# A change to a kernel

A Trainium2 kernel in Tile. Each change is traced through the code before it is run; then its result is given, and at the end why.

## The inputs

From the reference program:

~~~python
D_MODEL = 1024
BATCH = 1
SEQ = 256
DEPTH = 2
N_BRANCH = 4
HEAD_DIM = 64
BRANCH_WIDTH = D_MODEL // N_BRANCH
N_HEADS = BRANCH_WIDTH // HEAD_DIM
NORM_EPS = 1e-6
RW_DECAY_LORA = 64
RW_AAA_LORA = 64
RW_GATE_LORA = 128
RW_DECAY_SCALE = 0.606531
RW_LN_EPS = 64e-5
SB_BLOCK = 128
RET_CHUNK = 128
RET_GN_EPS = 1e-5
ROPE_BASE = 10000.0
CONV_WIDTH = 31
CONV_LN_EPS = 1e-5
D_FF = 2816
N_EXPERTS = 8
TOP_K = 2
D_FF_EXPERT = 1408
MOE_BLOCK = 256
RW_IN = 3 * BRANCH_WIDTH + RW_DECAY_LORA + RW_AAA_LORA + RW_GATE_LORA
SB_IN = 3 * BRANCH_WIDTH
RET_IN = 4 * BRANCH_WIDTH
CONV_IN = 2 * BRANCH_WIDTH
N_IN = RW_IN + SB_IN + RET_IN + CONV_IN
MIX_SPLITS = [RW_IN, RW_IN + SB_IN, RW_IN + SB_IN + RET_IN]
RW_SPLITS = [BRANCH_WIDTH, 2 * BRANCH_WIDTH, 3 * BRANCH_WIDTH,
             3 * BRANCH_WIDTH + RW_DECAY_LORA, 3 * BRANCH_WIDTH + RW_DECAY_LORA + RW_AAA_LORA]
N_A_LAYERS = DEPTH // 2
N_B_LAYERS = DEPTH - N_A_LAYERS
LRU_WIDTH = D_MODEL
LRU_HEADS = 8
def setup_inputs(seed=0):
    out = dict(first_inputs(seed))
    for name, value in second_inputs(seed + 1).items():
        if name != "x":
            out[name + "_2"] = value
    return out
def setup_inputs(seed=0):
    import zlib
    import numpy as np
    out = dict(_drawn_inputs(seed))
    spreads = {}
    factors = {'rw_k_k': 3.069,
     'rw_ln_b': 8.0,
     'conv_b': 4.878,
     'conv_ln_b': 8.0,
     'a_norm_2': 5.052,
     'a_gate_b_2': 8.0,
     'kv_norm_2': 8.0,
     'k_norm_2': 8.0,
     'cmp_pos_2': 28.139,
     'cmp_b1_2': 51.428,
     'cmp_b2_2': 37.368,
     'b_norm_2': 8.0,
     'b_gate_b_2': 64.0,
     'q_norm_2': 8.0,
     'f_norm_2': 3.169}
    for name, (base, spread) in spreads.items():
        noise = np.random.default_rng([zlib.crc32(name.encode()), seed]).standard_normal(out[name].shape)
        drawn = base * np.exp(spread * noise) if base else spread * noise
        out[name] = __import__('jax').numpy.asarray(drawn.astype(out[name].dtype))
    for name, factor in factors.items():
        out[name] = (out[name] * factor).astype(out[name].dtype)
    return out
~~~

## The kernel

This version passes the check below. Parts that the changes do not touch are left out, as marked.

~~~python
from contextlib import ExitStack, nullcontext
import numpy as np
import concourse.bass as bass
import concourse.tile as tile
from concourse import mybir
F32 = mybir.dt.float32
F32R = mybir.dt.float32r
BF16 = mybir.dt.bfloat16
I32 = mybir.dt.int32
U8 = mybir.dt.uint8
AF = mybir.ActivationFunctionType
ALU = mybir.AluOpType
AX = mybir.AxisListType
PSUM = bass.MemoryType.PSUM
RAW, NHL, SUB, MORE = 3, 3, 1024, 6
OFF = 2000
DEEP = dict(mix0=1, mix1=1)
HOW = dict(rec="00000000001010100")
SB = 4
P = 128
S = 256
D = 1024
KD = D // P
H = 4
HD = 64
C = 256
RWS = 0.606531
EPS = 1e-6
def _chunk_fm(w, cols, kgroups):
    out = []
    k = w.shape[0] // P
    wk = w.reshape(k, P, w.shape[1])
    for c in cols:
        k0 = 0
        for kg in kgroups:
            piece = wk[k0:k0 + kg][:, :, c]
            out.append(np.ascontiguousarray(piece.transpose(1, 0, 2)).reshape(P, -1))
            k0 += kg
    return out
QC = [np.arange(0, 512), np.concatenate([np.arange(512, 768), np.arange(1024, 1072)]), np.arange(768, 1024)]
def _cols(n, c):
    return [np.arange(i, min(i + c, n)) for i in range(0, n, c)]
class Pack:
    def __init__(self):
        self.parts, self.at, self.n = [], {}, 0
    def add(self, name, a):
        a = np.asarray(a, np.float32)
        self.at[name] = (self.n, a.shape[1])
        self.parts.append(a)
        self.n += a.shape[1]
    def col(self, name, v):
        v = np.asarray(v)
        self.add(name, v.reshape(-1, P).T)
    def row(self, name, v):
        v = np.asarray(v).reshape(1, -1)
        self.add(name, np.broadcast_to(v, (P, v.shape[1])))
    def array(self):
        return np.ascontiguousarray(np.concatenate(self.parts, axis=1))
def _pad_rows(w, top, total=P):
    out = np.zeros((total, w.shape[1]), np.float32)
    out[top:top + w.shape[0]] = w
    return out
# ... lines 63 to 88 left out
def masks():
    i = np.arange(P)
    c = {}
    c["sb"] = (i[:, None] < i[None, :]) & (i[:, None] // 32 == i[None, :] // 32)
    for lev in range(5):
        r, q = (i[:, None] % 32) >> lev, i[None, :32] >> lev
        c[f"mu{lev}"] = (q % 2 == 1) & (r == q - 1)
    return c
# ... lines 97 to 100 left out
    def tab(pos):
        ang = pos.astype(np.float32)[:, None] * fr[None, :]
        co, si = np.cos(ang), np.sin(ang)
        return np.concatenate([co, co], axis=1), np.concatenate([-si, si], axis=1)
# ... lines 105 to 119 left out
def mix_cols():
    rw = np.arange(1024)
    sb = 1024 + np.arange(768)
    ret = 1792 + np.arange(1024)
    cv = 2816 + np.arange(512)
    fm = [rw[:512], rw[512:], cv, ret[:512], ret[768:]]
    tm = [sb[:512], np.concatenate([sb[512:], ret[512:768]])]
    return fm, tm
def layout(inp, phases):
# ... lines 129 to 133 left out
    for l in range(2):
# ... lines 135 to 142 left out
        v.col("sbq", np.tile(g["sb_q_norm"][l], 2))
        v.col("sbk", np.tile(g["sb_k_norm"][l], 2))
# ... lines 145 to 220 left out
        pc = []
# ... lines 222 to 233 left out
class Prog:
    def __init__(self, ctx, tc, a, at, first):
        self.tc, self.nc, self.a, self.at = tc, tc.nc, a, at
        nc = self.nc
        self.cpool = ctx.enter_context(tc.tile_pool(name="cpool", bufs=1))
        self.ring = ctx.enter_context(tc.tile_pool(name="ring", bufs=1))
        self.act = ctx.enter_context(tc.tile_pool(name="act", bufs=1))
        self.pp = None
        self.ps = ctx.enter_context(tc.tile_pool(name="ps", bufs=1, space=PSUM))
        self.n = 0
        self.x = self.cpool.tile([P, KD, S], F32, name="x")
# ... lines 245 to 247 left out
        raw = self.ring.tile([P, 2048], F32, name=self.nm("raw"), tag="raw", bufs=RAW)
# ... lines 249 to 255 left out
        self.vec = self.cpool.tile([P, a["vec"].shape[1]], F32, name="vec")
        nc.scalar.dma_start(self.vec, a["vec"])
        self.cst = self.cpool.tile([P, a["cst"].shape[1]], F32, name="cst")
        self.msk = self.cpool.tile([P, a["msk"].shape[1]], U8, name="msk")
        self.pvec = None
        nc.sync.dma_start(self.cst[:, 0:2 * P], a["cst"][:, 0:2 * P])
        self.eps = {}
        for e in (1e-6, 1e-5, 64e-5):
            t = self.cpool.tile([P, 1], F32, name=f"eps{len(self.eps)}")
            nc.gpsimd.memset(t, e)
            self.eps[e] = t
        warm = self.cpool.tile([P, 1], F32, name="warm")
        nc.scalar.copy(warm, self.eps[1e-6])
    def keep_busy(self, n):
        o, any_ = self.bank("mx"), self.eps[1e-6].bitcast(BF16)[:, 0:1]
        for i in range(n):
            self.nc.tensor.matmul(o[:, :S], any_.to_broadcast([P, P]), any_.to_broadcast([P, S]), start=True, stop=True)
    def late(self):
        nc, a = self.nc, self.a
        if self.have_late:
            return
        self.have_late = True
        nc.sync.dma_start(self.cst[:, 2 * P:], a["cst"][:, 2 * P:])
        n = a["msk"].shape[1] // 2
        for i in range(2):
            m32 = self.ring.tile([P, 2048], F32, name=self.nm("raw"), tag="raw", bufs=RAW)
            nc.sync.dma_start(m32[:, 0:n], a["msk"][:, n * i:n * i + n])
            nc.gpsimd.tensor_copy(self.msk[:, n * i:n * i + n], m32[:, 0:n])
    def c(self, name):
        o, n = self.at["cst"][name]
        return self.cst[:, o:o + n]
    def v(self, name, j=None):
        vec, at = (self.vec, self.at["vec"]) if name in self.at["vec"] else self.pvec
        o, n = at[name]
        return vec[:, o:o + n] if j is None else vec[:, o + j:o + j + 1]
    def phase_vec(self, ap, at):
        t = self.t([ap.shape[1]], "pvec", 1)
        (self.nc.gpsimd if self.have_late else self.nc.sync).dma_start(t, ap)
        self.pvec = (t, self.at[at])
    def m(self, name):
        o, n = self.at["msk"][name]
        return self.msk[:, o:o + n]
    def nm(self, s):
        self.n += 1
        return f"{s}_{self.n}"
    def dbg(self, name, ap):
        if name in self.a:
            self.nc.sync.dma_start(self.a[name], ap)
    def bank(self, tag="lin"):
        return self.ps.tile([P, 512], F32, name=self.nm(tag), tag=tag, bufs=4)
    def t(self, shape, tag, bufs=2, dt=F32):
        return self.pp.tile([P] + list(shape), dt, name=self.nm(tag), tag=tag, bufs=bufs)
    def g(self, shape, tag, bufs=1, dt=F32):
        return self.act.tile([P] + list(shape), dt, name=self.nm(tag), tag=tag, bufs=bufs)
    def phase(self, name):
        prog = self
        class Phase:
            def __enter__(self):
                self.cm = prog.tc.tile_pool(name=prog.nm(name), bufs=1, reuse_waits="tile")
                prog.pp = self.cm.__enter__()
            def __exit__(self, *e):
                self.cm.__exit__(*e)
                prog.pp = None
        return Phase()
    def prefetch(self, w):
        for i in range(RAW):
            raw = self.ring.tile([P, 2048], F32, name=self.nm("raw"), tag="raw", bufs=RAW)
            self.nc.sync.dma_start(raw, w[i])
            self.ahead.append(raw)
    def piece(self, ap, k, n, lazy=False):
        nc = self.nc
        m = k * n
        raw = self.ahead.pop(0) if self.ahead and not self.own else None
        if raw is None:
            if not self.own and self.pieces % (RAW + self.more) < RAW:
                raw = self.ring.tile([P, 2048], F32, name=self.nm("raw"), tag="raw", bufs=RAW)
# ... lines 332 to 339 left out
        def part(k0):
            kc = min(per, k - k0)
            if self.parts % (NHL + self.deep) < NHL:
                hi = self.ring.tile([P, SUB], F32R, name=self.nm("whi"), tag="whi", bufs=NHL)
                lo = self.ring.tile([P, SUB], F32R, name=self.nm("wlo"), tag="wlo", bufs=NHL)
# ... lines 345 to 347 left out
            src = raw[:, k0 * n:(k0 + kc) * n]
            with self.tc.high_priority(offset=self.off):
                f = self.how.pop(0) if self.how else 0
                if first and k0 == 0:
# ... lines 352 to 417 left out
    def gained(self, d, gain, hi, lo):
        self.nc.scalar.activation(hi[:, d], self.x[:, d], AF.Copy, scale=self.v(gain, d))
        self.nc.vector.scalar_tensor_tensor(lo[:, d], self.x[:, d], self.v(gain, d), hi[:, d].bitcast(F32),
                                            op0=ALU.mult, op1=ALU.subtract)
    def squares(self, acc, gain, hi, lo, begin=None):
        nc = self.nc
        for j in range(KD // 2):
            sl = slice(2 * j, 2 * j + 2)
            if gain:
                with self.tc.high_priority(offset=2100) if j == 0 else nullcontext():
                    for d in (2 * j, 2 * j + 1):
                        self.gained(d, gain, hi, lo)
            if j == 0 and begin:
                self.begun = self.piece(*begin)
            if j == 0:
                nc.scalar.activation(acc, self.x[:, sl], AF.Square)
            else:
                sq = self.g([2, S], "nsq", 1)
                nc.scalar.activation(sq, self.x[:, sl], AF.Square)
                nc.vector.tensor_add(acc, acc, sq)
        nc.vector.tensor_add(acc[:, 0], acc[:, 0], acc[:, 1])
    def norm(self, gain, eps=EPS, want_row=True, want_col=False, begin=None):
        nc = self.nc
        if gain:
            x2 = self.x2 = self.g([KD, 2, S], "x2", 1, F32R)
            hi, lo = x2[:, :, 0], x2[:, :, 1]
        else:
            hi = lo = None
        acc = self.g([2, S], "nacc", 1)
        with self.tc.high_priority():
            self.squares(acc, gain, hi, lo, begin)
        rb = col = None
        if want_row:
            pb = self.bank("mx")
            nc.tensor.matmul(pb[:, :S], self.c("ones"), acc[:, 0], start=True, stop=True)
            rb = self.g([S], "rstd", 2)
            self.rnorm(rb, pb[:, :S], 1.0 / D, eps)
        if want_col:
            pc = self.bank("mx")
            for t in range(2):
                nc.tensor.matmul(pc[:, t:t + 1], acc[:, 0, t * P:(t + 1) * P], self.c("ones")[:, 0:1],
                                 start=True, stop=True)
            col = self.g([2], "rcol", 2)
            self.rnorm(col, pc[:, :2], 1.0 / D, eps)
        return hi, lo, rb, col
    def bc(self, ap, n, axis=1):
        return ap.unsqueeze(axis).to_broadcast([ap.shape[0], n, ap.shape[1]]) if axis == 1 else None
    def scaled(self, out, bank, rb):
        self.nc.vector.tensor_tensor(out, bank, self.bc(rb, 2), op=ALU.mult)
    def resid(self, j, bank):
        sl = slice(2 * j, 2 * j + 2)
        self.nc.vector.tensor_add(self.x[:, sl], self.x[:, sl], bank)
    def wide(self, w, first, kgroups, nf, x2, sink, tag):
        nc = self.nc
        nk = sum(kgroups)
        parts = []
        k0 = 0
        for g, kg in enumerate(kgroups):
            parts += [(k0 + a, kc, hi, lo) for a, kc, hi, lo in self.piece(w[first + g], kg, nf * P)]
# ... lines 477 to 497 left out
    def ffn(self, gain, w13, w2, between=None):
        nc = self.nc
        xhi, xlo, rb, _ = self.norm(gain)
        nff = 22
        g2 = self.t([nff, 2, S], "g2", 1, F32R)
        ghi, glo = g2[:, :, 0], g2[:, :, 1]
        tags = ("lin", "mx")
        for c in range(11):
            def sink(f, bank, c=c):
# ... lines 507 to 513 left out
                fb = self.sf
                nc.vector.tensor_tensor(fb, fb, self.bc(rb, 2), op=ALU.mult)
                if f == 1:
                    self.sa = fb
# ... lines 518 to 527 left out
            def sink(f, bank, j=j):
                for i in range(2):
                    nc.vector.tensor_add(self.x[:, 2 * j + f], self.x[:, 2 * j + f], bank[:, i])
# ... lines 531 to 536 left out
    def rows_bc(self, ap, shape):
        return ap.to_broadcast(shape)
    def transpose(self, out, in_):
        self.nc.tensor.transpose(out, in_, self.c("ident"))
    def rnorm(self, out, ps, scale, eps, shape=None):
        self.nc.scalar.activation(out, ps, AF.Sqrt, scale=scale, bias=self.eps[eps])
        self.nc.vector.reciprocal(out, out)
    def head_norm(self, y, tag, eps):
        nc = self.nc
        bufs = {"rp": 2, "s": SB}[tag]
        sq = self.t([2, S], tag, bufs)
        nc.scalar.activation(sq, y, AF.Square)
        vp = self.bank("mx").rearrange("p (f t) -> p f t", f=2)
        nc.tensor.matmul(vp, self.c("bmean"), sq, start=True, stop=True)
        rs = self.t([2, S], tag, bufs)
        self.rnorm(rs, vp, 1.0, eps)
        nc.vector.tensor_mul(y, y, rs)
    def log_exp(self):
        pin = self.tc.keep_in_program_order(self.nc.scalar.preload_act_table_set("natural_log_exp_and_others"))
        return self.tc.issue_after(pin.ins)
    def split(self, hi, lo, src):
        self.nc.scalar.copy(hi, src)
        return self.nc.vector.tensor_sub(lo, src, hi.bitcast(F32))
    def rwkv(self, l, X, y):
        nc = self.nc
        m, v, c = self.m, self.v, self.c
        T = lambda shape=(2, S), tag="rp", bufs=1, dt=F32: self.t(list(shape), tag, 2 if tag == "rp" else bufs, dt)
        CH = 2
        Xr, Xk, Xv, Xg = X
        ta = T([S], "rwta")
        nc.scalar.activation(ta[0:64], Xg[0:64, 0], AF.Tanh)
        nc.vector.tensor_copy(ta[64:128], Xg[64:128, 0])
        tg = T([S], "rwtg", 1)
        nc.scalar.activation(tg, Xg[:, 1], AF.Sigmoid)
        sw, av = T(tag="r1"), T(tag="r2")
        pbs = [self.bank("mx").rearrange("p (f t) -> p f t", f=2) for _ in range(2)]
        for f in range(2):
            for i, name in enumerate(("w2", "a2")):
                r0 = slice(i * HD, (i + 1) * HD)
                nc.tensor.matmul(pbs[i][:, f], v(name)[r0, f * P:(f + 1) * P], ta[r0], start=True, stop=True)
        for pb, dst, bias in zip(pbs, (sw, av), ("rw_w0", "rw_a0")):
            for f in range(2):
                nc.scalar.activation(dst[:, f], pb[:, f], AF.Sigmoid, bias=v(bias, f))
        cx = T([2, CH, P + 1], "r3")
        nc.gpsimd.memset(cx[:, :, :, 0:1], 0.0)
        for f in range(2):
            for ch in range(CH):
                nc.vector.tensor_tensor_scan(cx[:, f, ch, 1:], c("ones"), sw[:, f, ch * P:(ch + 1) * P], 0.0,
                                             op0=ALU.mult, op1=ALU.add)
        cm = T([2, CH, 2], "rwcm", 1)
# ... lines 587 to 590 left out
        for f in range(2):
            for ch in range(CH):
                nc.scalar.activation(ex[:, f, ch], cx[:, f, ch], AF.Exp, scale=-RWS, bias=cm[:, f, ch, 0:1])
                nc.scalar.activation(ei[:, f, ch], cx[:, f, ch, 1:], AF.Exp, scale=RWS, bias=cm[:, f, ch, 1:2])
        ecm = T([2], "rwec", 1)
        nc.scalar.activation(ecm, cm[:, :, 1, 1], AF.Exp)
        nc.vector.tensor_mul(ecm, ecm, ex[:, :, 0, P])
        sq, kk, kp = T(), T(tag="r3"), T(tag="rwkp", bufs=1)
        for f in range(2):
            nc.scalar.activation(sq[:, f], Xk[:, f], AF.Square, scale=v("rw_k_k", f))
        pb = self.bank("mx").rearrange("p (f t) -> p f t", f=2)
        nc.tensor.matmul(pb, c("bmean"), sq, start=True, stop=True)
        rn = T()
        nc.scalar.activation(rn, pb, AF.Sqrt, scale=float(HD))
        nc.vector.tensor_scalar(rn, rn, 1e-12, None, op0=ALU.max)
        nc.vector.reciprocal(rn, rn)
        omk = T([2], "rwok", 1)
        nc.vector.tensor_scalar(omk, v("rw_k_a"), -1.0, 1.0, op0=ALU.mult, op1=ALU.add)
        for f in range(2):
            nc.vector.scalar_tensor_tensor(kk[:, f], Xk[:, f], v("rw_k_k", f), rn[:, f],
                                           op0=ALU.mult, op1=ALU.mult)
            nc.vector.tensor_scalar(kp[:, f], av[:, f], v("rw_k_a", f), omk[:, f:f + 1],
                                    op0=ALU.mult, op1=ALU.add)
        nc.vector.tensor_mul(kp, kp, Xk)
        ar = T([2, 2, 2, P], "rwar", 1)
        kkc = kk.rearrange("p f (c t) -> p f c t", c=CH)
        for f in range(2):
            nc.vector.scalar_tensor_tensor(ar[:, f, :, 0], kkc[:, f], -1.0, ex[:, f, :, 0:P],
                                           op0=ALU.mult, op1=ALU.mult)
            nc.vector.tensor_mul(ar[:, f, :, 1], Xr[:, f].rearrange("p (c t) -> p c t", c=CH), ex[:, f, :, 1:])
        be, ka = T(tag="rwbe", bufs=1), T(tag="rwka", bufs=1)
# ... lines 622 to 626 left out
        pb = self.bank("mx").rearrange("p (c f d) -> p c f d", c=CH, f=2)
# ... lines 628 to 632 left out
        pb = self.bank("mx").rearrange("p (c f d) -> p c f d", c=2, f=2)
# ... lines 634 to 637 left out
        def products(src, ch):
            pbs = [self.bank("mx").rearrange("p (f i n) -> p f i n", i=2, f=2) for _ in range(2)]
            for f in range(2):
                for hf in range(2):
                    r0 = slice(hf * HD, (hf + 1) * HD)
                    nc.tensor.matmul(pbs[hf][:, f], src[r0, f, ch * P:(ch + 1) * P], ar[r0, f, ch],
                                     start=True, stop=True)
            return pbs
        tb, tb5, rv, N, x0 = [], [], [], [], []
        small = lambda tag: self.t([CH, H, 32], tag, 1)
        heads = lambda ap: ap.rearrange("p c h j -> p (c h) j")
        Np, Mp, a_ = small("rwta"), small("rwmp"), small("rwxp")
        x1 = self.t([CH, H, P], "rwx", 1)
        tri = [self.t([2, 2, H, P], tag, 1) for tag in ("rwtb", "macc")]
        nc.gpsimd.memset(x1, 0.0)
        for ch in range(CH):
# ... lines 654 to 663 left out
            for i, op in enumerate((ALU.is_gt, ALU.is_ge)):
                flat = tr[:, i].rearrange("p k h t -> p (k h) t")
                nc.gpsimd.affine_select(flat, flat, pattern=[[0, 2 * H], [1, P]], fill=0.0, base=0,
                                        channel_multiplier=-1, compare_op=op)
            x0.append(t32)
# ... lines 669 to 779 left out
        pb = self.bank("mx").rearrange("p (f t) -> p f t", f=2)
        nc.tensor.matmul(pb, c("bmean"), bo, start=True, stop=True)
        nc.vector.scalar_tensor_tensor(bo, pb, float(HD), Xv, op0=ALU.mult, op1=ALU.mult)
        nc.vector.tensor_add(y, y, bo)
        pb = self.bank("mx").rearrange("p (f t) -> p f t", f=2)
        for f in range(2):
            nc.tensor.matmul(pb[:, f], v("g2")[:, f * P:(f + 1) * P], tg, start=True, stop=True)
        nc.vector.tensor_mul(y, y, pb)
    def attend(self, at0, at1, vt, off):
# ... lines 789 to 801 left out
    def half(self, ap, hf):
        return ap.rearrange("p (f q) t -> p f q t", q=2)[:, :, hf]
    def scores(self, kz, q):
        nc = self.nc
        z = [self.bank("mx").rearrange("p (h t) -> p h t", h=2) for _ in range(2)]
        z1 = self.bank("mx").rearrange("p (h t) -> p h t", h=H)
        for f in range(2):
            for hf in range(2):
                nc.tensor.matmul(z[f][:, hf], kz[:, hf, f, 0:P], q[:, f], start=hf == 0, stop=hf == 1)
        for f in range(2):
            for hf in range(2):
                nc.tensor.matmul(z1[:, 2 * f + hf], kz[:, hf, f, P:], q[:, f, P:],
                                 start=f + hf == 0, stop=f + hf == 2)
        return z, z1
    def stick(self, l, qk, vt, y):
        nc = self.nc
        v, c = self.v, self.c
        T = lambda shape=(2, S), tag="s", bufs=SB, dt=F32: self.t(list(shape), tag, bufs, dt)
        ss = T([2, 8], "sbss", 1)
        for tb in range(2):
# ... lines 822 to 827 left out
        for tb in range(2):
# ... lines 829 to 874 left out
    def retention(self, l, pr, gt, vt, y):
        nc = self.nc
        v, c = self.v, self.c
        T = lambda shape=(2, S), tag="s", bufs=SB, dt=F32: self.t(list(shape), tag, bufs, dt)
# ... lines 879 to 896 left out
        for tb in range(2):
            nc.vector.tensor_tensor(vh[:, tb], vh[:, tb], mv[:, tb].unsqueeze(2).to_broadcast([P, H, HD]),
                                    op=ALU.subtract)
        z, z1 = self.scores(kz, q)
# ... lines 901 to 911 left out
    def conv(self, l, u, y):
        nc = self.nc
        v, c = self.v, self.c
        T = lambda shape=(2, S), tag="s", bufs=SB, dt=F32: self.t(list(shape), tag, bufs, dt)
# ... lines 916 to 927 left out
        nc.scalar.activation(sq, y, AF.Square)
        vp = self.bank("mx")
        for f in range(2):
            nc.tensor.matmul(vp[:, 0:S], c("cmean"), sq[:, f], start=f == 0, stop=f == 1)
        rs = T([S], "rwrv1", 1)
        self.rnorm(rs, vp[:, 0:S], 1.0, 1e-5)
        nc.vector.tensor_mul(y, y, self.bc(rs, 2))
        for f in range(2):
            nc.scalar.activation(y[:, f], y[:, f], AF.Silu, scale=v("conv_ln_w", f), bias=v("conv_ln_b", f))
    def mix(self, l):
        nc = self.nc
        v = self.v
        a = self.a
        T = lambda shape=(2, S), tag="s", bufs=SB, dt=F32: self.t(list(shape), tag, bufs, dt)
        xhi, xlo, rb, rc = self.norm(f"norm_mix{l}", want_col=True)
        w = a[f"Ww_in{l}"]
        if self.have_late:
# ... lines 945 to 948 left out
        X = [T(tag=t, bufs=1) for t in ("rwXr", "rwA", "rwXv", "rwB")]
        om = T([8], "rwom", 1)
        for ch in range(2):
            def sink(b, bank, ch=ch):
# ... lines 953 to 958 left out
                nc.gpsimd.memset(pt[:, :, 0:1], 0.0)
                self.scaled(pt[:, :, 1:], bank, rb)
                for f in range(2):
                    ft = 4 * ch + 2 * b + f
# ... lines 963 to 971 left out
            def sink(t, o, ch=ch):
                nc.scalar.activation((qk, vt)[ch][:, t], o, AF.Copy, scale=rc[:, t:t + 1])
# ... lines 974 to 976 left out
        def sink(b, bank):
            if b == 0:
                self.scaled(u[:, :, 30:], bank, rb)
            else:
                t = T()
                self.scaled(t, bank, rb)
                nc.scalar.activation(t, t, AF.Sigmoid)
                nc.vector.tensor_mul(u[:, :, 30:], u[:, :, 30:], t)
        self.fm(w, 8, [4, 4], 4, xhi, xlo, sink)
        pr = T([4, S], "retp", 1)
        self.fm(w, 10, [4, 4], 4, xhi, xlo, lambda b, bank: self.scaled(pr[:, 2 * b:2 * b + 2], bank, rb))
        gt = T(tag="gt", bufs=1)
        def sink(b, bank):
            self.scaled(gt, bank, rb)
            nc.scalar.activation(gt, gt, AF.Silu)
        self.fm(w, 12, [8], 2, xhi, xlo, sink)
        self.stick(l, qk, vt, br[1])
        self.retention(l, pr, gt, vt, br[2])
        self.conv(l, u, br[3])
        acc = T([KD, S], "macc", 1)
        sg = {}
        def gate(i):
            sg[i] = [acc[:, 0:4], acc[:, 4:8]] if i == 1 else [T([4, S], tag, 1) for tag in ("rwx", "rwar")]
            for ch in range(2):
                def sink(b, bank):
                    o = sg[i][ch][:, 2 * b:2 * b + 2]
                    self.scaled(o, bank, rb)
                    nc.scalar.activation(o, o, AF.Sigmoid)
                self.fm(a[f"Ww_gate{l}{i}"], 2 * ch, [4, 4], 4, xhi, xlo, sink)
        def branch(i):
# ... lines 1007 to 1009 left out
            def sink(b, bank):
                o = sg[i][b // 2][:, 2 * (b % 2):2 * (b % 2) + 2]
                sl = slice(2 * b, 2 * b + 2)
                if i == 0:
                    with self.tc.high_priority(offset=OFF):
                        nc.vector.tensor_mul(o, o, bank)
                        nc.vector.tensor_add(o, acc[:, sl], o)
                        self.split(mhi[:, sl], mlo[:, sl], o)
                    return
                nc.vector.tensor_mul(o, o, bank)
                if i != 1:
                    nc.vector.tensor_add(acc[:, sl], acc[:, sl], o)
            self.fm(a[f"Ww_branch{l}{i}"], 0, [2], 8, bhi, blo, sink, "mx", i == 0)
        for i in (1, 2, 3):
# ... lines 1024 to 1030 left out
    def moe(self, after):
        nc, c, v, a = self.nc, self.c, self.v, self.a
        T = lambda shape, tag, bufs=1, dt=F32: self.t(list(shape), tag, bufs, dt)
# ... lines 1034 to 1045 left out
        def tokens(q):
            for d in range(4 * q, 4 * q + 4):
                nc.scalar.activation(xg[:, d], self.x[:, d], AF.Copy, scale=v("norm_ffn1", d))
            out = []
            for tb in range(2):
                pt = self.bank("mx")
                for d in range(4):
                    self.transpose(pt[:, d * P:(d + 1) * P], xg[:, 4 * q + d, tb * P:(tb + 1) * P])
                out.append(pt)
            return out
        def token_split(q, pts):
            sl = slice(512 * q, 512 * (q + 1))
            for tb in range(2):
                self.split(hhi[:, tb, sl], hlo[:, tb, sl], pts[tb])
        pl = self.bank("mx").rearrange("p (t e) -> p t e", e=P)
        def logits(ks):
            for k in ks:
                for tb in range(2):
                    nc.tensor.matmul(pl[:, tb], self.x[:, k, tb * P:(tb + 1) * P], rg[:, k],
                                     start=k + tb == 0, stop=k + tb == KD)
        logits(range(KD))
        pts = [tokens(q) for q in range(2)]
        self.keep_busy(4)
        L = T([2, 8], "lg")
        nc.vector.tensor_copy(L, pl[:, 0:2, 0:8])
        gt, eq = T([2, 8, 8], "gt"), T([2, 8, 8], "eq")
        sel, cnt = T([2, 8], "sel", 1, BF16), T([2, 8], "cnt")
        lj = L.unsqueeze(2).to_broadcast([P, 2, 8, 8])
        le = L.unsqueeze(3).to_broadcast([P, 2, 8, 8])
        nc.vector.tensor_tensor(gt, lj, le, op=ALU.is_gt)
        nc.vector.tensor_tensor(eq, lj, le, op=ALU.is_equal)
        nc.vector.tensor_mul(eq, eq, v("jlte").rearrange("p (e j) -> p e j", e=8).unsqueeze(1)
                             .to_broadcast([P, 2, 8, 8]))
        nc.vector.tensor_add(gt, gt, eq)
        nc.vector.tensor_reduce(cnt, gt, axis=AX.X, op=ALU.add)
        nc.vector.tensor_scalar(sel, cnt, 2.0, None, op0=ALU.is_lt)
        pp = self.bank("mx")
        nc.tensor.matmul(pp[:, 0:16], tri, sel.rearrange("p t e -> p (t e)"), start=True, stop=False)
        nc.tensor.matmul(pp[:, 8:16], one, sel[:, 0], start=False, stop=True)
        pos = T([2, 8], "pos")
        nc.vector.scalar_tensor_tensor(pos, pp[:, 0:16].rearrange("p (t e) -> p t e", t=2), 1.0, sel,
                                       op0=ALU.add, op1=ALU.mult)
        for q in range(2):
            token_split(q, pts[q])
        gr = T([2, 8, 4], "gr", 1, F32R)
        def weights():
            _, _, _, rc = self.norm(None, want_row=False, want_col=True)
            gate, mx = T([2, 8], "gate"), T([2, 1], "mx1")
            nc.vector.tensor_reduce(mx, L, axis=AX.X, op=ALU.max)
            nc.vector.tensor_tensor(gate, L, mx.to_broadcast([P, 2, 8]), op=ALU.subtract)
            for tb in range(2):
                nc.scalar.activation(gate[:, tb], gate[:, tb], AF.Exp, scale=rc[:, tb:tb + 1])
            nc.vector.tensor_mul(gate, gate, sel)
            nc.vector.tensor_reduce(mx, gate, axis=AX.X, op=ALU.add)
            nc.vector.reciprocal(mx, mx)
            nc.vector.tensor_tensor(gate, gate, mx.to_broadcast([P, 2, 8]), op=ALU.mult)
            for i, src in enumerate((gate, rc.unsqueeze(2).to_broadcast([P, 2, 8]))):
                nc.vector.tensor_copy(gr[:, :, :, 2 * i], src)
                nc.vector.tensor_tensor(gr[:, :, :, 2 * i + 1], src, gr[:, :, :, 2 * i].bitcast(F32),
                                        op=ALU.subtract)
        mosti = T([1], "mosti", 1, I32)
        def longest():
            pcn = self.bank("mx")
            for tb in range(2):
                nc.tensor.matmul(pcn[:, 0:8], one, sel[:, tb], start=tb == 0, stop=tb == 1)
            most = T([1], "most")
            nc.vector.tensor_reduce(most, pcn[:, 0:8], axis=AX.X, op=ALU.max)
            nc.vector.tensor_copy(mosti, most)
        def experts(base):
            ps = pos
            if base:
                ps = T([2, 8], "pos2")
                nc.vector.tensor_scalar(ps, pos, float(-base), None, op0=ALU.add)
            rows = [None] * 4
            def gather(e2):
                G, GT, gs = T([2, 2, P], "G", 2, F32R), T([2, S], "GT", 2, F32R), T([2, 2], "gs", 2)
                for tb in range(2):
                    for i in range(2):
                        e = 2 * e2 + i
                        nc.vector.tensor_scalar(G[:, tb, i], v("iota"), ps[:, tb, e:e + 1], None, op0=ALU.is_equal)
                ehi, elo = T([KD, 2, P], "ehi", 2, F32R), T([KD, 2, P], "elo", 2, F32R)
                for d2 in range(4):
                    for src, dst in ((hhi, ehi), (hlo, elo)):
                        pt = self.bank("mx").rearrange("p (d n) -> p d n", d=2)
                        for i in range(2):
                            d = 2 * d2 + i
                            for tb in range(2):
                                nc.tensor.matmul(pt[:, i], src[:, tb, d * P:(d + 1) * P],
                                                 G[:, tb].rearrange("p e n -> p (e n)"), start=tb == 0, stop=tb == 1)
                        o = dst[:, 2 * d2:2 * d2 + 2].rearrange("p d e n -> p d (e n)")
                        (nc.vector.tensor_copy if e2 == 0 and src is hlo else nc.scalar.copy)(o, pt)
                rows[e2] = ehi, elo, gs, GT
                return G
            def slots(e2, G):
                ehi, elo, gs, GT = rows[e2]
                pg = self.bank("mx")[:, 0:8].rearrange("p (e n) -> p e n", e=2)
                for i in range(2):
                    for tb in range(2):
                        nc.tensor.matmul(pg[:, i], G[:, tb, i], gr[:, tb, 2 * e2 + i], start=tb == 0, stop=tb == 1)
                nc.vector.tensor_reduce(gs, pg.rearrange("p e (n h) -> p e n h", h=2), axis=AX.X, op=ALU.add)
                pt = self.bank("mx").rearrange("p (e t) -> p e t", e=2)
                for i in range(2):
                    for tb in range(2):
                        self.transpose(pt[:, i, tb * P:(tb + 1) * P], G[:, tb, i].bitcast(F32))
                nc.scalar.copy(GT, pt)
            G = gather(0)
            if not base:
                weights()
                longest()
# ... lines 1155 to 1164 left out
        reg = nc.values_load(mosti[0:1, 0:1], min_val=0, max_val=S)
        with self.tc.If(reg > P):
            experts(P)
        self.more, self.own = 0, False
    def expert(self, e, ehi, elo, gs, GT):
        nc = self.nc
        T = lambda shape, tag, bufs=1, dt=F32: self.t(list(shape), tag, bufs, dt)
        w13, w2 = self.a[f"Wm13{e}"], self.a[f"Wm2{e}"]
        ghi, glo = T([11, P], "ghi", 1, F32R), T([11, P], "glo", 1, F32R)
        rs = gs[:, 1:2]
        for ci, n in enumerate((512, 512, 384)):
            sa = T([512], "sa", 2)
            def sink_a(t, o):
                nc.scalar.activation(sa[:, :n], o, AF.Silu, scale=rs)
            def sink_b(t, o):
                nc.vector.scalar_tensor_tensor(sa[:, :n], o, rs, sa[:, :n], op0=ALU.mult, op1=ALU.mult)
                pt = self.bank("mx")
                for j in range(n // P):
                    self.transpose(pt[:, j * P:(j + 1) * P], sa[:, j * P:(j + 1) * P])
                sl = slice(4 * ci, 4 * ci + n // P)
                self.split(ghi[:, sl], glo[:, sl], pt[:, :n].rearrange("p (j s) -> p j s", s=P))
# ... lines 1186 to 1188 left out
        def scale(b, o):
            ns = slice(512 * b, 512 * (b + 1))
            nc.scalar.activation(yhi[:, ns], o, AF.Copy, scale=gs[:, 0:1])
            nc.vector.scalar_tensor_tensor(ylo[:, ns], o, gs[:, 0:1], yhi[:, ns].bitcast(F32),
                                           op0=ALU.mult, op1=ALU.subtract)
        def scatter(j):
            po = self.bank("mx").rearrange("p (d t) -> p d t", d=2)
            for i in range(2):
                ds = slice((2 * j + i) * P, (2 * j + i + 1) * P)
                nc.tensor.matmul(po[:, i], yhi[:, ds], GT, start=True, stop=False)
                nc.tensor.matmul(po[:, i], ylo[:, ds], GT, start=False, stop=True)
            self.resid(j, po)
        if e == 7:
            for b in range(2):
                def sink(t, o, b=b):
                    scale(b, o)
                    for j in (2 * b, 2 * b + 1):
                        scatter(j)
# ... lines 1207 to 1222 left out
    def rates(self):
        nc, lam = self.nc, self.v("lam")
        self.sc, self.nsc = (self.cpool.tile([P, 8], F32, name=n) for n in ("sc", "nsc"))
        u = self.t([8], "fa", 2)
        with self.log_exp():
            nc.scalar.activation(u, lam, AF.Abs)
            nc.scalar.activation(u, u, AF.Exp, scale=-1.0)
            nc.scalar.activation(u, u, AF.Ln, bias=1.0)
        nc.vector.tensor_scalar(self.sc, lam, -1.0, 0.0, op0=ALU.mult, op1=ALU.max)
        nc.vector.tensor_add(u, u, self.sc)
        nc.vector.tensor_scalar(self.sc, u, -8.0, None, op0=ALU.mult)
        nc.vector.tensor_scalar(self.nsc, u, 4.0, None, op0=ALU.mult)
    def recurrent(self):
        nc, c, v, a = self.nc, self.c, self.v, self.a
        T = lambda shape=(2, S), tag="t512", bufs=4, dt=F32: self.t(list(shape), tag, bufs, dt)
        self.keep_busy(10)
        xhi, xlo, rb, _ = self.norm("a_norm", begin=(a["Wa_in"][0], 4, 512))
        self.phase_vec(a["rvec"], "rvec")
        sc, nsc = self.sc, self.nsc
# ... lines 1242 to 1244 left out
        def conv(j, bank):
            xp = T([2, 3 + S], "xp", 2)
            nc.gpsimd.memset(xp[:, :, 0:3], 0.0)
            self.scaled(xp[:, :, 3:], bank, rb)
            x = xs[j] = T(tag=f"x{j}", bufs=1)
            for f in range(2):
                d = 2 * j + f
                nc.gpsimd.tensor_scalar(x[:, f], xp[:, f, 3:], v("cw", 24 + d), v("cb", d), op0=ALU.mult, op1=ALU.add)
                for k in range(3):
                    nc.vector.scalar_tensor_tensor(x[:, f], xp[:, f, k:k + S], v("cw", 8 * k + d), x[:, f],
                                                   op0=ALU.mult, op1=ALU.add)
        def gates(j):
# ... lines 1257 to 1259 left out
            for f in range(2):
                d = 2 * j + f
                for i in range(2):
                    o = (8 * i + d) * P
                    nc.tensor.matmul(pg[i][:, f], v("gw")[:, o:o + P], x[:, f], start=True, stop=True)
                nc.scalar.activation(als[j][:, f], pg[0][:, f], AF.Sigmoid, bias=v("gb", d))
                nc.scalar.activation(gis[j][:, f], pg[1][:, f], AF.Sigmoid, bias=v("gb", 8 + d))
                last.append(nc.scalar.activation(ths[j][:, f], als[j][:, f], AF.Tanh, scale=nsc[:, d:d + 1]))
            nc.vector.tensor_mul(gis[j], gis[j], x)
        def coefficients():
            with self.tc.issue_after(last[-1].ins):
                for j in range(4):
                    sq = nc.scalar.activation(ths[j], ths[j], AF.Sqrt)
                    if j < 2:
                        nc.vector.tensor_mul(gis[j], gis[j], ths[j])
            with self.tc.issue_after(sq.ins):
                for j in range(4):
                    for f in range(2):
                        d = 2 * j + f
                        ex = nc.scalar.activation(als[j][:, f], als[j][:, f], AF.Exp, scale=sc[:, d:d + 1])
            last.append(ex)
        def scan(j):
            if j > 1:
                nc.vector.tensor_mul(gis[j], gis[j], ths[j])
            nc.vector.scalar_tensor_tensor(ths[j], als[j], 1.0, gis[j], op0=ALU.add, op1=ALU.mult)
            for f in range(2):
                nc.vector.tensor_tensor_scan(xs[j][:, f], als[j][:, f], ths[j][:, f], 0.0, op0=ALU.mult, op1=ALU.add)
        def outs(j):
            sl = slice(2 * j, 2 * j + 2)
            with self.tc.issue_after(last[-1].ins):
                nc.scalar.activation(ys[j], ys[j], AF.Gelu_apprx_tanh)
            nc.vector.tensor_mul(ys[j], ys[j], xs[j])
            return self.split(yhi[:, sl], ylo[:, sl], ys[j])
        def sink2(j, bank):
            ys[j] = T(tag=f"y{j}", bufs=1)
            self.scaled(ys[j], bank, rb)
            if j > 1:
                with self.tc.issue_after(first[0].ins):
                    scan(j)
                    outs(j)
        W = a["Wa_in"]
# ... lines 1301 to 1305 left out
        def early():
            scan(0)
            first.append(outs(0))
            with self.tc.issue_after(first[0].ins):
                scan(1)
                outs(1)
# ... lines 1312 to 1334 left out
    def rope_tm(self, out, x, A, B):
        nc = self.nc
        n = x.shape[1]
        hd = HD // 2
        t = self.t([n, HD], "rope", 1)
        nc.vector.tensor_tensor(t[:, :, 0:hd], x[:, :, hd:], self.bc(B[:, 0:hd], n), op=ALU.mult)
        nc.vector.tensor_tensor(t[:, :, hd:], x[:, :, 0:hd], self.bc(B[:, hd:], n), op=ALU.mult)
        nc.vector.tensor_tensor(out, x, self.bc(A, n), op=ALU.mult)
        nc.vector.tensor_add(out, out, t)
    def tables(self, g, co, si, tag, n):
        nc = self.nc
        hd = HD // 2
        A, B = self.t([n, HD], tag + "A", 1), self.t([n, HD], tag + "B", 1)
        co = co.rearrange("p (n d) -> p n d", n=n)
        si = si.rearrange("p (n d) -> p n d", n=n)
        nc.vector.tensor_tensor(A, co, self.bc(g, n), op=ALU.mult)
        nc.vector.tensor_tensor(B[:, :, 0:hd], si[:, :, 0:hd], self.bc(g[:, hd:], n), op=ALU.mult)
        nc.vector.tensor_tensor(B[:, :, hd:], si[:, :, hd:], self.bc(g[:, 0:hd], n), op=ALU.mult)
        return A, B
    def nsa(self):
        nc, c, v, a = self.nc, self.c, self.v, self.a
        T = lambda shape=(2, S), tag="t512", bufs=2, dt=F32: self.t(list(shape), tag, bufs, dt)
# ... lines 1357 to 1364 left out
        nc.vector.tensor_copy(idb, c("ident"))
# ... lines 1366 to 1372 left out
        nc.gpsimd.tensor_copy(rep, c("ident").rearrange("p (g n) -> p g n", g=4).unsqueeze(2).to_broadcast([P, 4, 4, 32]))
# ... lines 1374 to 1390 left out
            def sink(t, o):
                nc.scalar.activation((kt, vt)[ch][:, t], o, AF.Copy, scale=rc[:, t:t + 1])
# ... lines 1393 to 1398 left out
        def qlin(ch):
            cols = QC[ch]
            def sink(t, o):
                n = 256 if ch else 512
                nc.scalar.copy(q[:, t, cols[0]:cols[0] + n], o[:, :n])
                if ch == 1:
                    nc.vector.scalar_tensor_tensor(gt[:, 1 - t], o[:, n:], rc[:, t:t + 1], v("gb"),
                                                   op0=ALU.mult, op1=ALU.add)
            self.tmaj(a["Wb_in"], 2 * ch, [4, 4], len(cols), bhi, blo, 2, sink)
# ... lines 1408 to 1423 left out
        def hidden(j, chi, clo):
            hid = T([S], "hid", 1)
            def sink(t, o):
                nc.vector.tensor_add(hid, o, v(f"b1{j}"))
                nc.scalar.activation(hid, hid, AF.Gelu_apprx_tanh)
            self.tmaj(a[f"Wc1{j}"], 0, [8, 8], 256, chi, clo, 1, sink)
            return hid
# ... lines 1431 to 1466 left out
        for tb in range(2):
# ... lines 1468 to 1489 left out
        def qstat(hb):
            h8 = slice(8 * hb, 8 * hb + 8)
            for tb in range(2):
                sq = T([512])
                nc.scalar.activation(sq, q[:, tb, 512 * hb:512 * hb + 512], AF.Square, scale=rc[:, tb:tb + 1])
                nc.vector.tensor_reduce(qs[:, 1 - tb, h8], sq.rearrange("p (h d) -> p h d", d=HD), axis=AX.X, op=ALU.add)
            self.rnorm(qs[:, :, h8], qs[:, :, h8], 1.0 / HD, EPS)
            for tb in range(2):
                nc.vector.tensor_scalar(qs[:, 1 - tb, h8], qs[:, 1 - tb, h8], rc[:, tb:tb + 1], HD ** -0.5,
                                        op0=ALU.mult, op1=ALU.mult)
            nc.vector.tensor_scalar(nqs[:, :, h8], qs[:, :, h8], -1.0, None, op0=ALU.mult)
        def qrope(hb):
            for tb in range(2):
                qr = qrs[tb] = T([8, HD], "qr", 2)
                self.rope_tm(qr, q[:, tb, 512 * hb:512 * hb + 512].rearrange("p (h d) -> p h d", d=HD),
                             qA[:, tb], qB[:, tb])
        qrs = {}
        def qprep(hb):
            for tb in range(2):
                qr = qrs[tb]
                pt = self.bank("mx").rearrange("p (f t) -> p f t", f=4)
                for f in range(4):
                    self.transpose(pt[:, f], qr[:, 2 * f:2 * f + 2].rearrange("p h d -> p (h d)"))
                nc.scalar.copy(qT[:, 4 * hb:4 * hb + 4, tb * P:(tb + 1) * P], pt)
# ... lines 1514 to 1641 left out
ALL = ("mix0", "ffn", "mix1", "moe", "rec", "f0", "nsa", "f1")
def kernel(**inputs):
# ... lines 1644 to 1646 left out
    arrays, at = layout(inputs, ALL)
    a = {}
    for name, x in arrays.items():
        a[name] = nc.dram_tensor(name, x.shape, mybir.dt.from_np(x.dtype), kind="ExternalInput").ap()
    a["out"] = nc.dram_tensor("out", (P, KD * S), F32, kind="ExternalOutput").ap()
# ... lines 1652 to 1657 left out
~~~

## The check

Each version is built for the chip and then run in the instruction-level simulator with its race detector on. The run must end, and the outputs must be finite and agree with the reference within bounds. A version can fail by a data race, a semaphore race, a deadlock, NaN or inf, wrong values, a read of memory that it has not written, or a refusal by the build. The simulator fills memory that was never written with NaN and refuses most reads of bytes that still belong to an earlier tile. Tile gives a tile its slot at its first write; tiles of one tag take their slots in the order in which the code first writes them, while other ready work may be reordered; a deadlock over slots is found when the kernel is built.

## Change 1, to the kernel above

~~~diff
--- before.py
+++ after.py
@@ -446,19 +446,20 @@
         acc = self.g([2, S], "nacc", 1)
         with self.tc.high_priority():
             self.squares(acc, gain, hi, lo, begin)
-        rb = col = None
+        pc = self.bank("mx")
+        for t in range(2):
+            nc.tensor.matmul(pc[:, t:t + 1], acc[:, 0, t * P:(t + 1) * P], self.c("ones")[:, 0:1],
+                             start=True, stop=True)
+        col = self.g([2], "rcol", 2)
+        self.rnorm(col, pc[:, :2], 1.0 / D, eps)
+        rb = None
         if want_row:
             pb = self.bank("mx")
-            nc.tensor.matmul(pb[:, :S], self.c("ones"), acc[:, 0], start=True, stop=True)
+            for t in range(2):
+                nc.tensor.matmul(pb[:, t * P:(t + 1) * P], col[:, t:t + 1].to_broadcast([P, P]), self.c("ident"),
+                                 start=True, stop=True)
             rb = self.g([S], "rstd", 2)
-            self.rnorm(rb, pb[:, :S], 1.0 / D, eps)
-        if want_col:
-            pc = self.bank("mx")
-            for t in range(2):
-                nc.tensor.matmul(pc[:, t:t + 1], acc[:, 0, t * P:(t + 1) * P], self.c("ones")[:, 0:1],
-                                 start=True, stop=True)
-            col = self.g([2], "rcol", 2)
-            self.rnorm(col, pc[:, :2], 1.0 / D, eps)
+            nc.scalar.copy(rb, pb[:, :S])
         return hi, lo, rb, col
     def bc(self, ap, n, axis=1):
         return ap.unsqueeze(axis).to_broadcast([ap.shape[0], n, ap.shape[1]]) if axis == 1 else None
@@ -549,8 +550,10 @@
         vp = self.bank("mx").rearrange("p (f t) -> p f t", f=2)
         nc.tensor.matmul(vp, self.c("bmean"), sq, start=True, stop=True)
         rs = self.t([2, S], tag, bufs)
-        self.rnorm(rs, vp, 1.0, eps)
-        nc.vector.tensor_mul(y, y, rs)
+        nc.scalar.activation(rs, vp, AF.Sqrt, bias=self.eps[eps])
+        for f in range(2):
+            nc.vector.reciprocal(rs[:, f], rs[:, f])
+            nc.vector.tensor_mul(y[:, f], y[:, f], rs[:, f])
     def log_exp(self):
         pin = self.tc.keep_in_program_order(self.nc.scalar.preload_act_table_set("natural_log_exp_and_others"))
         return self.tc.issue_after(pin.ins)
@@ -563,11 +566,12 @@
         T = lambda shape=(2, S), tag="rp", bufs=1, dt=F32: self.t(list(shape), tag, 2 if tag == "rp" else bufs, dt)
         CH = 2
         Xr, Xk, Xv, Xg = X
-        ta = T([S], "rwta")
-        nc.scalar.activation(ta[0:64], Xg[0:64, 0], AF.Tanh)
-        nc.vector.tensor_copy(ta[64:128], Xg[64:128, 0])
-        tg = T([S], "rwtg", 1)
-        nc.scalar.activation(tg, Xg[:, 1], AF.Sigmoid)
+        ta, tg = T([S], "rwta"), T([S], "rwtg", 1)
+        pin = self.tc.keep_in_program_order(nc.scalar.preload_act_table_set("sigmoid_and_others"))
+        with self.tc.issue_after(pin.ins):
+            nc.scalar.activation(ta[0:64], Xg[0:64, 0], AF.Tanh)
+            nc.vector.tensor_copy(ta[64:128], Xg[64:128, 0])
+            nc.scalar.activation(tg, Xg[:, 1], AF.Sigmoid)
         sw, av = T(tag="r1"), T(tag="r2")
         pbs = [self.bank("mx").rearrange("p (f t) -> p f t", f=2) for _ in range(2)]
         for f in range(2):
@@ -603,7 +607,8 @@
         rn = T()
         nc.scalar.activation(rn, pb, AF.Sqrt, scale=float(HD))
         nc.vector.tensor_scalar(rn, rn, 1e-12, None, op0=ALU.max)
-        nc.vector.reciprocal(rn, rn)
+        for f in range(2):
+            nc.vector.reciprocal(rn[:, f], rn[:, f])
         omk = T([2], "rwok", 1)
         nc.vector.tensor_scalar(omk, v("rw_k_a"), -1.0, 1.0, op0=ALU.mult, op1=ALU.add)
         for f in range(2):
@@ -1079,14 +1084,12 @@
         nc.vector.tensor_add(gt, gt, eq)
         nc.vector.tensor_reduce(cnt, gt, axis=AX.X, op=ALU.add)
         nc.vector.tensor_scalar(sel, cnt, 2.0, None, op0=ALU.is_lt)
-        pp = self.bank("mx")
+        pp = self.bank()
         nc.tensor.matmul(pp[:, 0:16], tri, sel.rearrange("p t e -> p (t e)"), start=True, stop=False)
         nc.tensor.matmul(pp[:, 8:16], one, sel[:, 0], start=False, stop=True)
         pos = T([2, 8], "pos")
         nc.vector.scalar_tensor_tensor(pos, pp[:, 0:16].rearrange("p (t e) -> p t e", t=2), 1.0, sel,
                                        op0=ALU.add, op1=ALU.mult)
-        for q in range(2):
-            token_split(q, pts[q])
         gr = T([2, 8, 4], "gr", 1, F32R)
         def weights():
             _, _, _, rc = self.norm(None, want_row=False, want_col=True)
@@ -1122,7 +1125,11 @@
                 for tb in range(2):
                     for i in range(2):
                         e = 2 * e2 + i
-                        nc.vector.tensor_scalar(G[:, tb, i], v("iota"), ps[:, tb, e:e + 1], None, op0=ALU.is_equal)
+                        g = nc.vector.tensor_scalar(G[:, tb, i], v("iota"), ps[:, tb, e:e + 1], None, op0=ALU.is_equal)
+                if e2 == base == 0:
+                    with self.tc.issue_after(g.ins):
+                        for q in range(2):
+                            token_split(q, pts[q])
                 ehi, elo = T([KD, 2, P], "ehi", 2, F32R), T([KD, 2, P], "elo", 2, F32R)
                 for d2 in range(4):
                     for src, dst in ((hhi, ehi), (hlo, elo)):
~~~

### Trace

**Step 1. The hunks in order.**
- `norm`: `pc` (tag "mx") and `col` (tag "rcol", 2 slots) are now made on every call. `rb` (tag "rstd") comes from two matmuls of a broadcast `col` against `ident`, then a ScalarE copy.
- `head_norm`: the Sqrt is written out; reciprocal and multiply run per `f` on `rs[:, f]` and `y[:, f]`.
- `rwkv` start: `ta` and `tg` are made together, a table preload of "sigmoid_and_others" is pinned, and three instructions are traced under `issue_after(pin.ins)`.
- `rwkv`: the reciprocal of `rn` is split per `f`.
- `moe`: `pp` moves from tag "mx" to "lin".
- `moe`: `token_split` moves from after `pos` into `gather`, after the `G` writes, with `issue_after(g.ins)`.

**Step 2. Values in `norm`.** `pc[:, t:t+1]` has lhsT `acc[:, 0, t*P:(t+1)*P]` and rhs one column of ones. So partition m holds the sum over k of acc[k, 128t+m], and after `rnorm` `col[m, t]` is the rstd of token 128t+m. For `pb`, lhsT[k, m] = col[k, t] for all m, and rhs is the identity. Output [m, n] = sum over k of col[k, t]·ident[k, n] = col[n, t]. For t=0 this fills columns 0..127 with tokens 0..127, for t=1 columns 128..255 with tokens 128..255. Every partition gets the same row, which is what `rb` was. `nc.scalar.copy(rb, pb[:, :S])` reads 256 written columns. The value agrees.

**Step 3. PSUM flags.** Two `start=True` matmuls share a bank. The Trainium skill's PSUM page says the first matmul's flag clears bits over the bank and quadrants, not data. Neither column range accumulates later, so the second clearing loses nothing. 256 fp32 columns are 1 KiB, inside the 2 KiB bank. Closed.

**Step 4. Operands.** The stationary operand is SBUF F32 with step 0 on the free dimension and 128 columns; its partition dimension steps normally. `keep_busy` already passes `any_.to_broadcast([P, P])` as a stationary operand, there in BF16. `col` and `ident` are both F32, so the operand dtypes match.

**Step 5. Is `ident` loaded before the first `norm`?** `__init__` loads only `self.cst[:, 0:2 * P]`; `late()` loads the rest. The first `mix` calls `norm` before its `if self.have_late:` line. If `ident` lay beyond column 255, this would read unwritten bytes. The lines of consts that fix the order are left out. `ones` and `ident` are each 128 wide, so two such matrices fill the early part exactly. `ones` must be among them because the old `norm` used it at the same place. What the second 128 columns are is not printed. This stays an open risk, though two square constants loaded early fits ident plus ones.

**Step 6. Slots in `norm`.** With `want_row`, "mx" order is `pc` then `pb`. `pc` is released by the Sqrt of `rnorm(col, ...)`, `pb` by the copy. `pb` needs `col`, which does not need `pb`, so no circle arises. With `want_row=False` (`weights`), only `pc` is taken, as before. "rcol" has 2 slots. Within a mix or nsa one long-lived `rc` takes one; the next `norm` takes the other, and a third waits for the first one's readers, which belong to an earlier phase. `col` is 8 bytes per partition, so no space question arises.

**Step 7. `head_norm` and `rn`.** `activation(sq, y)` and `sq` of shape [2, S] fit a `y` with an f dimension of 2. For f=0 and f=1 together the loop covers all of `rs` and `y`. The old `rnorm(rs, vp, 1.0, eps)` used scale 1.0 and the same bias. `vp` is still read once. `rn` is likewise covered in both halves after the max. In-place reciprocal and the following multiply are same-engine read-after-write pairs, which Tile orders with semaphores. Closed.

**Step 8. The table pin.** The skill's ScalarE page lists tanh and sigmoid in `sigmoid_and_others`, so both pinned activations are served. `issue_after` adds edges only for instructions on the pin's engine: Tanh and Sigmoid are ordered; the VectorE copy is free. `log_exp` uses the same two calls. `ta` and `tg` get slots at first write and have different tags, so moving the `tile()` call changes no slot. Could a pin close a circle? It would need a ScalarE instruction traced earlier that waits on one traced later. `rwkv`'s own lines show none; the caller's lines are left out.

**Step 9. "mx" slots in `moe`.** `pl` takes slot 0. `tokens` makes four `pt`: three take slots 1 to 3, and the fourth waits for `pl`, released by `nc.vector.tensor_copy(L, ...)`. That copy needs only the logits matmuls. `keep_busy(4)` wants a sixth "mx" tile, so it waits until `token_split` releases a `pt`.

Suspicion: does `token_split` now wait on something behind `keep_busy`? Its `tensor_sub` follows `g`, which reads `ps` = `pos`, which reads `pp`. Were `pp` still on "mx", its first write would stand behind `keep_busy`'s tile in the tag, and the chain `keep_busy` → `tensor_sub` → `g` → `pos` → `pp` → `keep_busy` would close. The changed line is `pp = self.bank()`, tag "lin", with its own 4 banks (4+4=8). `pp`'s matmuls then need only `sel`, `tri`, `one` and a "lin" slot, and may be issued on TensorE ahead of the blocked `keep_busy`, as other ready work may be reordered. `sel` comes from `L` on VectorE. The chain is then acyclic.

**Step 10. After the move.** `gather(0)` writes `G`, then `token_split` writes `hhi`, `hlo`, then the matmuls read them. The guard `e2 == base == 0` is true only for e2=0, base=0; in `experts(P)`, base is 128, so it is false and the split is not repeated. `G = gather(0)` runs before `weights()` and `longest()`, whose "mx" banks come after all pts. The gather's `pt` banks come after `keep_busy`'s; those matmuls need `hhi`, produced after the same `tensor_sub`s, which release all four pts. `g` is bound four times; the last, tb=1 and i=1, is the one used. The ScalarE halves of `split` carry no edge and can run early. The tags of `hhi` and `hlo` are in left-out lines.

**Step 11. Remaining reads of PSUM.** `tensor_sub(lo, src, hi)` takes one PSUM input, which is legal. `pos` reads `pp` columns 0..15, all written: the first matmul sets 0..15, the second adds into 8..15.

**Step 12. Weighing.** No step produced a fault. The riskiest slot chain is `token_split` behind `pos`, closed by `pp = self.bank()`. The riskiest read is `self.c("ident")` in the first `norm`, resting on the early load of `cst[:, 0:2 * P]`, whose contents are not printed; it would show as a read of unwritten memory. A pinned table load meeting an unseen slot order would show as a deadlock. The forecast is that the version passes.

Verdict before the run: it passes the check (chance of passing: 78 in 100).

### Result

The version passed the check. It also gave the right result on a Trainium2 chip.

## Why change 1 passed

A near version deadlocked:

~~~text
DeadlockException: Deadlock detected!
Tile whi_1135_7948 (needed by I-7950, InstTensorCopy from kernel.py::355) is waiting for a slot of tag 'whi' of pool 'ring' (bufs=3); all of that tag's slots are held by whi_1128_7934, whi_1130_7938, whi_1133_7944.
Tile mx_1089_7790 (needed by I-7791, InstMatmult from kernel.py::272) is waiting for a slot of tag 'mx' of pool 'ps' (bufs=4); all of that tag's slots are held by mx_1085_7766, mx_1086_7771, mx_1087_7780, mx_1088_7785.
Tile raw_1186_8178 (needed by I-8179, InstDMACopy from kernel.py::334) is waiting for a slot of tag 'raw' of pool 'ring' (bufs=3); all of that tag's slots are held by raw_1132_7942, raw_1138_7978, raw_1180_8142.
[cut]
~~~

From that version to this one:

~~~diff
--- before.py
+++ after.py
@@ -1085,5 +1085,5 @@
         nc.vector.tensor_reduce(cnt, gt, axis=AX.X, op=ALU.add)
         nc.vector.tensor_scalar(sel, cnt, 2.0, None, op0=ALU.is_lt)
-        pp = self.bank("mx")
+        pp = self.bank()
         nc.tensor.matmul(pp[:, 0:16], tri, sel.rearrange("p t e -> p (t e)"), start=True, stop=False)
         nc.tensor.matmul(pp[:, 8:16], one, sel[:, 0], start=False, stop=True)
~~~

The riskiest place is the moved `token_split`. Its four `pts` banks are released only when `tensor_sub` has read them. `with self.tc.issue_after(g.ins):` now holds each `tensor_sub` on VectorE behind the last `G` write, which reads `pos`, which reads `pp`. `pp = self.bank()` puts `pp` on tag "lin", outside the four "mx" slots, so `pos` needs no `pts` to be freed.

The near version had `pp = self.bank("mx")`. Its message says mx_1089, needed by a matmul, finds all four "mx" slots held by mx_1085 to mx_1088. It places that matmul at `kernel.py::272`, which by the marks of the left-out lines is the matmul in `keep_busy`. By the order of the `bank("mx")` calls in `moe`, mx_1089 is then the bank of `keep_busy(4)`, and the held four, numbered just before it, are the `pts`.

The given rule is that tiles of one tag are first written in code order, so `pp` stood behind that bank. The circle was: `keep_busy` waits for `pts`, `pts` for `tensor_sub`, that for `g`, `pos`, `pp`, and `pp` for `keep_busy`. The `whi` and `raw` waits are likely consequences.

In the kernel before the change `pp` was also on "mx". There `token_split` had no `issue_after`, so the `pts` could be released without `pos`.

The trace in hindsight. Step 9 decided it: it wrote out the same circle that the near version's deadlock supports and closed it with `pp = self.bank()`.

Step 10 has one false phrase: "`hhi`, produced after the same `tensor_sub`s". In `split`, `hhi` is written by `nc.scalar.copy(hi, src)`, before the `tensor_sub`, which reads it; only `hlo` comes from the `tensor_sub`. The conclusion about slots stands, since the `tensor_sub`s need none of the gather's banks.

Step 5 left open whether `ident` lies in the early load; the passing run settles that for this program. Step 6 guessed at the phases that use "rcol", and Step 8 rested on left-out callers; the pass shows that neither the slots nor the pin deadlocked. The chip result was reported separately as right.

To carry over. When an `issue_after` edge delays the instructions that release tiles of a tag, check whether anything before that edge needs a later tile of the same tag; here the four `pts` held all four "mx" slots until their `tensor_sub`s, which the edge put behind `pp`.
